# A change to a kernel

A Trainium2 kernel in raw Bass. Each change is traced through the code before it is run; then its result is given, and at the end why.

## The inputs

From the reference program:

~~~python
D_MODEL = 1024
BATCH = 1
SEQ = 256
DEPTH = 1
MEM_LEN = 256
DA_HEADS = 4
DA_HEAD_DIM = 64
DA_V_DIM = 2 * DA_HEAD_DIM
DA_QK_WIDTH = DA_HEADS * 2 * DA_HEAD_DIM
DA_WIDTH = DA_HEADS * DA_V_DIM
RW_HEADS = 4
RW_HEAD_DIM = 64
RW_WIDTH = RW_HEADS * RW_HEAD_DIM
RW_DECAY_LORA = 64
RW_AAA_LORA = 64
RW_GATE_LORA = 128
RW_COLS = 3 * RW_WIDTH + RW_DECAY_LORA + RW_AAA_LORA + RW_GATE_LORA
MEM_HEADS = 4
MEM_HEAD_DIM = 64
MEM_WIDTH = MEM_HEADS * MEM_HEAD_DIM
D_MIX = DA_WIDTH + RW_WIDTH + MEM_WIDTH
D_IN = 2 * DA_QK_WIDTH + DA_WIDTH + RW_COLS + MEM_WIDTH
Q_BLOCK = 128
N_GROUPS = 4
EXPERTS_PER_GROUP = 4
N_EXPERTS = N_GROUPS * EXPERTS_PER_GROUP
TOP_K_IN_GROUP = 2
D_EXPERT = 512
RMS_EPS = 1e-6
RW_GN_EPS = 64e-5
MASK_VALUE = -1e30
DEPTH_2 = 2
HEAD_DIM = 64
N_HEADS = D_MODEL // HEAD_DIM
A_HEADS = N_HEADS // 2
A_BRANCHES = ((128, 1), (512, 4), (2048, 16))
B_HEADS = N_HEADS - A_HEADS
B_Q_RANK = D_MODEL // 4
IDX_HEADS = 8
IDX_DIM = 32
TOPK_MAX = 256
def setup_inputs(seed=0):
    out = dict(first_inputs(seed))
    for name, value in second_inputs(seed + 1).items():
        if name != "x":
            out[name + "_2"] = value
    return out
def setup_inputs(seed=0):
    import zlib
    import numpy as np
    out = dict(_drawn_inputs(seed))
    spreads = {}
    factors = {'da_lambda_q2': 2.722,
     'da_lambda_k2': 22.514,
     'rw_w2': 22.561,
     'rw_k_k': 23.313,
     'rw_k_a': 3.92,
     'rw_gn_w': 18.435,
     'rw_gn_b': 29.231,
     'mem_norm': 7.357,
     'mem_q_norm': 7.652,
     'mem_k_norm': 8.0,
     'b_group_router': 15.965,
     'b_expert_router': 30.75,
     'final_g_2': 23.823,
     'hyb_cq_g_2': 49.007,
     'swa_sinks_2': 11.321,
     'da_q_norm': 8.0,
     'da_k_norm': 5.717,
     'da_lambda_q1': 46.376,
     'da_lambda_k1': 64.0,
     'da_subln': 6.274,
     'ffn_norm': 6.031,
     'norm_g_2': 2.695,
     'rel_bias_table_2': 3.867}
    for name, (base, spread) in spreads.items():
        noise = np.random.default_rng([zlib.crc32(name.encode()), seed]).standard_normal(out[name].shape)
        drawn = base * np.exp(spread * noise) if base else spread * noise
        out[name] = jnp.asarray(drawn.astype(out[name].dtype))
    for name, factor in factors.items():
        out[name] = (out[name] * factor).astype(out[name].dtype)
    return out
~~~

## The kernel

This version passes the check below. Parts that the changes do not touch are left out, as marked.

~~~python
from contextlib import ExitStack
import numpy as np
import concourse.bass as bass
from concourse import mybir
F32 = mybir.dt.float32
F32R = mybir.dt.float32r
I32 = mybir.dt.int32
ALU = mybir.AluOpType
ACT = mybir.ActivationFunctionType
AX = mybir.AxisListType
P = 128
S = 256
T = S // P
D = 1024
KD = D // P
HD = 64
SLOT_TILES = 3
SLOT = KD * SLOT_TILES * P
GU = 2 * KD * P
PIECES = {"a": (0, GU // 2), "b": (GU // 2, GU), "d": (GU, SLOT)}
PIECE_STEPS = {lo // (SLOT_TILES * P): part_ for part_, (lo, _) in PIECES.items()}
BIG = 1e30
GONE = -3e38
D_FF, D_EXPERT, N_EXPERTS = 2816, 512, 16
FF_TILES = D_FF // P
EXPERT_TILES = D_EXPERT // P
MOE_TILES = N_EXPERTS * EXPERT_TILES
GROUPS = 4
GROUP_TILES = MOE_TILES // GROUPS
N_RW, N_QKV, N_MEM, N_OUT, N_HYB, N_SWA = 3, 5, 2, 3, 8, 4
RW_TILES = (6, 7, 2, 3, 0, 1, 4, 5)
RW0 = 0
QKV0 = RW0 + N_RW
# ... lines 34 to 44 left out
N_SLOTS = FFD0 + FF_TILES
PCOL = {}
# ... lines 47 to 50 left out
PCOLS = sum(n for _, n in PCOL.values())
PROW = {}
for _name, _n in (("gn_w", 256), ("gn_b", 256), ("b_router", 20), ("sinks", 16), ("final_g", 1024)):
    PROW[_name] = sum(n for _, n in PROW.values()), _n
PROWS = sum(n for _, n in PROW.values())
SMALLW = {}
for _name, _n in (("w2a2", 256), ("g2", 256), ("router", 160), ("wq", 1536)):
    SMALLW[_name] = sum(n for _, n in SMALLW.values()), _n
SMALLWS = sum(n for _, n in SMALLW.values())
LEVELS = (1, 2, 4, 8, 16, 32, 64)
CONSTS = {}
# ... lines 62 to 65 left out
CONSTW = sum(n for _, n in CONSTS.values())
DA_SLOPES = [2.0 ** (-8.0 * (h + 1) / 4) for h in range(4)]
KAPPA = float(np.exp(-0.5))
LAM_INIT = 0.8 - 0.6
RMS_EPS = 1e-6
TOP_ROUNDS = S // 4 // 8
RW_GN_EPS = 64e-5
def block_program(nc, wstream, x_in, mem_in, pos_in, pos_cols_in, pcol_in, prow_in, smallw_in, const_in, table_in, bias_lookup_in,
                  bias_dram, out):
    ctx = ExitStack()
    with ctx:
        def sb(name, shape, dt=F32):
            return ctx.enter_context(nc.sbuf_tensor(name, shape, dt))
        sems = {}
        def S_(name):
            if name not in sems:
                sems[name] = ctx.enter_context(nc.semaphore(name))
            return sems[name]
        raw = sb("raw", [P, 2, SLOT])
        w_hi = sb("w_hi", [P, 2, SLOT], F32R)
        w_lo = sb("w_lo", [P, 2, SLOT], F32R)
# ... lines 87 to 100 left out
        ps = ctx.enter_context(nc.psum_tensor("ps", [P, 8, 512], F32))
        def at(kb, *shape):
            n = int(np.prod(shape))
            o = int(kb * 256)
            assert o + n <= arena_kb * 256
            v = arena[:, o:o + n]
            names = "abcd"[:len(shape)]
            if len(shape) > 1:
                v = v.rearrange(f"p ({' '.join(names)}) -> p {' '.join(names)}", **dict(zip(names[1:], shape[1:])))
            return v
        def part(table, of, name):
            o, n = table[name]
            return of[:, o:o + n]
        def pc(name):
            return part(PCOL, pcol, name)
        def pr(name):
            return part(PROW, prow, name)
        def cst(name):
            return part(CONSTS, const, name)
        def sw(name):
            return part(SMALLW, smallw, name)
        ident = cst("ident")
        taken = [0]
        def stats(n):
            o = taken[0]
            taken[0] += n
            assert taken[0] <= 256
            return stat[:, o:o + n]
# ... lines 129 to 131 left out
        minus_half = stats(2)
# ... lines 133 to 160 left out
        two = {name: at(8 + 2 * i if i < 8 else 16 + 2 * i, 2, S) for i, name in enumerate(
            ("sig", "cum", "cumx", "a", "kk0", "sq", "kkn", "kp", "b", "tmp", "e0", "e1", "e2"))}
        rw_ar = at(60, 2, T, 2, P)
        rw_b, rw_k, rw_rk = at(64, 2, S), at(66, 2, S), at(68, 2, S)
# ... lines 165 to 195 left out
        def rts(*shape):
            n = int(np.prod(shape))
            o = rt_taken[0]
            rt_taken[0] += n
            v = at(4, 1024)[:, o:o + n]
            return v if len(shape) == 1 else v.rearrange("p (a b) -> p a b", b=shape[1])
# ... lines 202 to 221 left out
        def n_dest(view, c):
            return lambda t, w: view[:, t, c:c + w]
# ... lines 224 to 244 left out
            n_first = [j for j, it in enumerate(tiles) if it[0] != "T"]
# ... lines 246 to 263 left out
        def side_job(n, t):
            return T * (n - QKV0) + t
# ... lines 266 to 286 left out
        DA_UNITS = 8
        QUAD = 4
        def pv_place(u):
            return ps[:, 6 + u // QUAD % 2, P * (u % QUAD):P * (u % QUAD) + P]
        def by_token(v, t):
            return v.rearrange("p (j t e) -> p j t e", t=T, e=P)[:, :, t, :]
        def g_of(i):
            return pc("norm_g")[:, 8 * i:8 * i + 8]
# ... lines 295 to 306 left out
        def turned(c, k):
            bank = 6 + k // 2 % 2 if c == 1 else 4 + k // 2
            return ps[:, bank, S * (k % 2):S * (k % 2) + S]
        ffs = [(MOE0, MOE_TILES, 0), (FFA0, FF_TILES, MOE_TILES), (FFB0, FF_TILES, MOE_TILES + FF_TILES),
               (FFC0, FF_TILES, MOE_TILES + 2 * FF_TILES), (FFD0, FF_TILES, MOE_TILES + 3 * FF_TILES)]
        def plus(value, i, per):
            return value if i is None else i * per + value
        def ff_loop(eng, tile, tiles, unroll=None):
            unroll = unroll or (EXPERT_TILES if tiles == MOE_TILES else 2)
            tile(0)
            tile(1)
            with eng.Fori(0, (tiles - 4) // unroll) as i:
                for j in range(unroll):
                    tile(2 + j, i, unroll)
            tile(tiles - 2)
            tile(tiles - 1)
        def group_tiles(eng, tile, flush):
            for g in range(GROUPS):
                ff_loop(eng, lambda f, i=None, per=0: tile(g, f, i, per), GROUP_TILES, EXPERT_TILES)
                if g % 2:
                    flush(g)
        block = ctx.enter_context(nc.Block())
        @block.sync
        def _(sp):
            def load(part_, slot, n, i=None):
                lo, hi = PIECES[part_]
                src = wstream[n, :, lo:hi] if i is None else wstream[bass.ds(2 * i + n, 1), :, lo:hi].rearrange(
                    "o p n -> (o p) n")
                if n >= 2:
                    sp.wait_ge(S_(f"hi_{part_}"), plus(n - 1, i, 2))
                    sp.wait_ge(S_(f"lo_{part_}"), plus(n - 1, i, 2))
                sp.dma_start(raw[:, slot, lo:hi], src).then_inc(S_(f"raw_{part_}{slot}"), 16)
            for t in range(T):
                sp.dma_start(x_res[:, t, :], x_in[P * t:P * t + P, :]).then_inc(S_(f"x_loaded{t}"), 16)
            for n in range(2):
                for part_ in PIECES:
                    load(part_, n, n)
            load("a", 0, 2)
            load("b", 0, 2)
# ... lines 346 to 355 left out
            sp.wait_ge(S_("out_written"), 16 * T)
        @block.gpsimd
        def _(pool):
            def inverse_rms(i):
                pool.wait_ge(S_("ssq_ready"), i + 1)
                if i:
                    pool.wait_ge(S_("xs_ready"), i)
                    pool.wait_ge(S_("xs1_ready"), i)
                nc.gpsimd.tensor_scalar(meansq, ssq, RMS_EPS, None, ALU.add).then_inc(S_("meansq_ready"), 1)
                pool.wait_ge(S_("meansq_ready"), i + 1)
                nc.gpsimd.tensor_tensor(rstd, meansq, minus_half, ALU.pow).then_inc(S_("rstd_ready"), 1)
            pool.dma_start(tab[0:34, :], table_in).then_inc(S_("tab_loaded"), 16)
            pool.dma_start(oh[0:34], bias_lookup_in).then_inc(S_("tab_loaded"), 16)
            nc.gpsimd.memset(minus_half, -0.5).then_inc(S_("pool_const"), 1)
            pool.wait_ge(S_("pool_const"), 1)
            inverse_rms(0)
            pool.wait_ge(S_("raw_d0"), 16)
            pool.dma_start(const[:, P:CONSTW], const_in[:, P:CONSTW]).then_inc(S_("const_loaded"), 16)
            at_wq, at_gain = SMALLW["wq"][0], PROW["final_g"][0]
            pool.dma_start(smallw[:, 0:at_wq], smallw_in[:, 0:at_wq]).then_inc(S_("smallw_loaded"), 16)
            pool.dma_start(prow[:, 0:at_gain], prow_in[0:at_gain].partition_broadcast(P)).then_inc(S_("prow_loaded"), 16)
            pool.dma_start(posi[:, 0:S], pos_in[0:1, :].rearrange("a s -> (a s)").partition_broadcast(P)
                           ).then_inc(S_("pos_loaded"), 16)
            pool.dma_start(posi[:, S:S + T], pos_cols_in).then_inc(S_("pos_loaded"), 16)
            pool.wait_ge(S_("l1t_ready"), 2)
            pool.wait_ge(S_("elem_done"), 1)
            for i, lvl in enumerate(LEVELS[1:]):
                if i >= 2:
                    pool.wait_ge(S_("inv_prod"), 2 * i - 2)
                m = cst("level_t")[:, P * (i + 1):P * (i + 2)].unsqueeze(1).broadcast_to([P, 8, P])
                nc.gpsimd.tensor_tensor(levt[i % 2], l1t, m, ALU.mult).then_inc(S_("lev_ready"), 1)
            pool.wait_ge(S_("inv_mm"), 2 * (len(LEVELS) - 1))
            pool.dma_start(mem_sb[:, :, :], mem_in.rearrange("(t p) d -> p t d", p=P)).then_inc(S_("mem_loaded"), 16)
            inverse_rms(1)
            pool.wait_ge(S_("att_scores"), 1)
            for v in range(2):
                row = vec_sb[0:16, v, P - 1:P]
                pool.dma_start(bias_dram[v], bass.AP(row.tensor, row.offset, [list(row.ap[0]), [-1, P], [1, 3 * P]])
                               ).then_inc(S_("vec_stored"), 16)
            pool.wait_ge(S_("att_out"), ATT1[1] // QUAD)
            pool.dma_start(smallw[:, at_wq:SMALLWS], smallw_in[:, at_wq:SMALLWS]).then_inc(S_("smallw_loaded"), 16)
            pool.dma_start(prow[:, at_gain:PROWS], prow_in[at_gain:PROWS].partition_broadcast(P)).then_inc(
                S_("prow_loaded"), 16)
            for i in (2, 3):
                inverse_rms(i)
            pool.wait_ge(S_("vec_stored"), 32)
            pool.wait_ge(S_("y_added"), 2)
            pool.dma_start(zb, bias_dram[0].rearrange("h p c -> p h c")).then_inc(S_("bias_loaded"), 16)
            inverse_rms(4)
            pool.wait_ge(S_("bias_loaded"), 16)
            pool.wait_ge(S_("key_mask"), T)
            for u in range(*ATT3):
                un = units[u]
                w = un["nk"] * P
                if u - ATT3[0] >= 2:
                    pool.wait_ge(S_("att_max"), u - 1)
                nc.gpsimd.tensor_tensor(bz[:, u % 2, :, 0:w], un["z"],
                                        smask[:, un["t"], 0:w].unsqueeze(1).broadcast_to([P, 2, w]), ALU.add
                                        ).then_inc(S_("att_bz"), 1)
            pool.wait_ge(S_("att_out"), ATT3[1] // QUAD)
# ... lines 416 to 420 left out
        def _(act):
            step = [0]
            def link(ins):
                step[0] += 1
                ins.then_inc(S_("act_step"), 1)
                act.wait_ge(S_("act_step"), step[0])
            def split_hi(n, part_, i=None, per=0):
                slot = n % 2
                lo, hi = PIECES[part_]
                if n >= 2:
                    act.wait_ge(S_(f"{part_}_used"), plus(n - 1, i, per))
                act.wait_ge(S_(f"raw_{part_}{slot}"), plus(16 * (n // 2 + 1), i, 8 * per))
                nc.scalar.activation(w_hi[:, slot, lo:hi], raw[:, slot, lo:hi], ACT.Copy).then_inc(
                    S_(f"hi_{part_}"), 1)
            def proj(n, evacuate=True):
                if n + 1 < N_SLOTS and n >= OUT0:
                    for part_ in PIECES:
                        split_hi(n + 1, part_)
                if not evacuate:
                    return
                act.wait_ge(S_("d_used"), n + 1)
                pair, n_first, places = psum_places(n)
                last = None
                groups = []
                for j, it, views in places:
                    if it[0] == "T":
                        groups.append((it[1], views[0]))
                    elif it[0] == "W":
                        groups += [(it[1][:, t, :], views[t][:, 0:8]) for t in range(T)]
                    else:
                        groups += [(it[1][:, t, it[2]:it[2] + P], views[t]) for t in range(T)]
                for dst, src in groups:
                    last = nc.scalar.activation(dst, src, ACT.Copy)
                last.then_inc(S_("evacuated"), 1)
            def split_all(n):
                for part_ in PIECES:
                    split_hi(n, part_)
            def side_out(n, t):
                act.wait_ge(*((S_("d_used"), n + 1) if t else (S_("side_psum"), n - QKV0 + 1)))
                tiles = side[n]
                for view in {id(v): v for v, _ in tiles}.values():
                    cols = [c for v, c in tiles if v is view]
                    j = [v is view for v, _ in tiles].index(True)
                    w = P * len(cols)
                    ins = nc.scalar.activation(view[:, t, cols[0]:cols[0] + w], ps[:, 6 + t, P * j:P * j + w], ACT.Copy)
                ins.then_inc(S_("side_out"), 1)
            def norm(c, wait=None):
                norm_squares(c, wait)
                norm_hi(c)
# ... lines 470 to 500 left out
            def exp_unit(u):
                un = units[u]
                w = un["nk"] * P
                act.wait_ge(S_("att_max"), u + 1)
                for m in range(2):
                    ins = nc.scalar.activation(se[:, u % 4, m, 0:w], se[:, u % 4, m, 0:w], ACT.Exp,
                                               bias=nmax[:, u % 4, m:m + 1], accum_out=den[:, u % 8, m:m + 1])
                ins.then_inc(S_("att_exp"), 1)
                if un["kind"] == "c" and u % QUAD == QUAD - 1:
                    at_ = u % 8 - (QUAD - 1)
                    act.wait_ge(S_("sink_max"), (u - ATT4[0]) // QUAD + 1)
                    nc.scalar.activation(esink[:, at_:at_ + QUAD], nsink, ACT.Exp).then_inc(S_("sink_exp"), 1)
            def evac_unit(u):
                un = units[u]
                nb = un["nk"] * (1 if un["kind"] == "da" else 2)
                act.wait_ge(S_("att_tr"), u + 1)
                if u >= 2:
                    act.wait_ge(S_("att_pv"), u - 1)
                nc.scalar.activation(pt[:, u % 2, 0:nb].rearrange("p b t -> p (b t)"), ps[:, 4 + u % 2, 0:nb * P],
                                     ACT.Copy).then_inc(S_("att_pt"), 1)
            def attention(u0, u1):
                for i in range(u0, u1 + 3):
                    if u0 <= i - 2 < u1:
                        evac_unit(i - 2)
                    if i < u1:
                        exp_unit(i)
            def feed_forward(n0, tiles, f0):
                def tile(f, i=None, per=0):
                    n = n0 + f
                    if n + 1 < N_SLOTS:
                        split_hi(n + 1, "a", i, per)
                        split_hi(n + 1, "b", i, per)
                    act.wait_ge(S_("b_used"), plus(n + 1, i, per))
                    if f0 + f >= 2:
                        act.wait_ge(S_("h_ready"), plus(f0 + f - 1, i, per))
                    nc.scalar.activation(silu[:, f % 2, :], ps[:, 4 + f % 2, 0:S], ACT.Silu).then_inc(
                        S_("silu_ready"), 1)
                    if n + 1 < N_SLOTS:
                        split_hi(n + 1, "d", i, per)
                ff_loop(act, tile, tiles)
            def gather(pair):
                for q in range(4):
                    act.wait_ge(S_("pick_psum"), 4 * pair + q + 1)
                    for k in (2 * q, 2 * q + 1):
                        ins = nc.scalar.activation(xT_hi[:, k, :], ps[:, 4 + q, S * (k % 2):S * (k % 2) + S],
                                                   ACT.Copy, scale=norms[3]["gain"][:, k:k + 1])
                    ins.then_inc(S_("pick_hi"), 1)
            def experts_by_group():
                gather(0)
                act.wait_ge(S_("sel_t_psum"), 1)
                nc.scalar.activation(sel_t.rearrange("p g s -> p (g s)"), ps[:, 0:2, :].rearrange("p b s -> p (b s)"),
                                     ACT.Copy)
                nc.scalar.activation(gate_pl, ps[:, 2, 0:16], ACT.Copy).then_inc(S_("places_ready"), 1)
                def h_hi_part(F, i=None, per=0):
                    b = F % 2
                    act.wait_ge(S_("ht_psum"), plus(F + 1, i, per))
                    if F >= 2:
                        act.wait_ge(S_("d_used"), plus(MOE0 + F - 1, i, per))
                    nc.scalar.activation(h_hi[:, b, 0:P], ps[:, 6 + b, 0:P], ACT.Copy).then_inc(S_("ht_hi"), 1)
                def evac(g):
                    act.wait_ge(S_("d_used"), MOE0 + GROUP_TILES * (g + 1))
                    nc.scalar.activation(y_grp[:, g, :], ps[:, 2 * (g % 2):2 * (g % 2) + 2, :].rearrange(
                        "p b s -> p (b s)"), ACT.Copy).then_inc(S_("y_grp_ready"), 1)
                def tile(g, f, i, per):
                    F = GROUP_TILES * g + f
# ... lines 566 to 578 left out
                def flush(g):
                    h_hi_part(GROUP_TILES * (g + 1) - 1)
                    evac(g)
                    if g == 1:
                        gather(1)
# ... lines 584 to 590 left out
            norm(0)
            split_all(RW0 + 1)
            proj(RW0)
            split_all(RW0 + 2)
            act.wait_ge(S_("rw_mixed"), 1)
            nc.scalar.activation(rw_tanh[0:64, :], rw_x[0:64, 6, :], ACT.Tanh)
            nc.scalar.activation(rw_sg, rw_x[:, 7, :], ACT.Sigmoid).then_inc(S_("rw_act_in"), 1)
            act.wait_ge(S_("lam_sum"), 1)
            act.wait_ge(S_("const_loaded"), 16)
            nc.scalar.activation(lame, ps[:, 0, 0:2], ACT.Exp).then_inc(S_("lam_exp"), 1)
            act.wait_ge(S_("vec_psum"), 1)
            nc.scalar.activation(vec_sb[0:16].rearrange("p v j -> p (v j)"),
                                 ps[0:16, 1:3, :].rearrange("p v j -> p (v j)"), ACT.Copy).then_inc(S_("vec_ready"), 1)
            proj(RW0 + 1)
            act.wait_ge(S_("rw_lora"), 1)
            for j in range(2):
                nc.scalar.activation(two["sig"][:, j, :], ps[:, 0, S * j:S * j + S], ACT.Sigmoid, bias=pc("w0")[:, j:j + 1])
            for j in range(2):
                ins = nc.scalar.activation(two["a"][:, j, :], ps[:, 1, S * j:S * j + S], ACT.Sigmoid,
                                           bias=pc("a0")[:, j:j + 1])
            ins.then_inc(S_("rw_sig"), 1)
            split_all(QKV0)
            proj(RW0 + 2)
            act.wait_ge(S_("rw_kksum"), 1)
            nc.scalar.activation(two["sq"].rearrange("p j s -> p (j s)"), ps[:, 3, :], ACT.Sqrt).then_inc(S_("rw_kknorm"), 1)
            nc.scalar.activation(g_tok.rearrange("p t s -> p (t s)"), ps[:, 2, :], ACT.Copy).then_inc(S_("g_ready"), 1)
            act.wait_ge(S_("rw_cum"), 1)
            for j in range(2):
                for c in range(T):
                    w = slice(P * c, P * c + P)
                    q = 2 * j + c
                    nc.scalar.activation(two["e1"][:, j, w], two["cum"][:, j, w], ACT.Exp, scale=-KAPPA,
                                         bias=mid[:, q:q + 1])
                    nc.scalar.activation(two["e2"][:, j, w], two["cum"][:, j, w], ACT.Exp, scale=KAPPA,
                                         bias=nmid[:, q:q + 1])
                    nc.scalar.activation(two["e0"][:, j, w], two["cumx"][:, j, w], ACT.Exp, scale=-KAPPA,
                                         bias=mid[:, q:q + 1])
            nc.scalar.activation(fac, fac, ACT.Exp, scale=-KAPPA).then_inc(S_("rw_exp"), 1)
            side_out(QKV0, 0)
            split_all(QKV0 + 1)
            side_out(QKV0, 1)
            act.wait_ge(S_("rw_tok"), 1)
            nc.scalar.activation(v_tok.rearrange("p t s -> p (t s)"), ps[:, 4, :], ACT.Copy)
            nc.scalar.activation(b_tok, ps[:, 5, 0:S], ACT.Copy)
            nc.scalar.activation(k_tok, ps[:, 5, S:2 * S], ACT.Copy)
            nc.scalar.activation(rk_sum.rearrange("p t h -> p (t h)"), ps[:, 3, 0:8], ACT.Copy).then_inc(S_("tok_ready"), 1)
            for c in range(T):
                act.wait_ge(S_("rw_gram"), c + 1)
                for i in range(2):
                    ins = nc.scalar.activation(
                        l1t[:, 4 * c + i:4 * c + 4:2, :],
                        ps[:, i, :].rearrange("p (j a t) -> p j a t", j=2, a=2)[:, :, 0, :], ACT.Copy)
                ins.then_inc(S_("l1t_ready"), 1)
                if c == 0:
                    split_all(QKV0 + 2)
                side_out(QKV0 + 1, c)
            side_out(QKV0 + 2, 0)
            for i in range(len(LEVELS) - 1):
                for g in range(T):
                    act.wait_ge(S_("inv_prod"), 2 * i + g + 1)
                    if i:
                        act.wait_ge(S_("inv_mm"), 2 * i - 1 + g)
                    nc.scalar.activation(prod[:, 4 * g:4 * g + 4].rearrange("p u t -> p (u t)"), ps[:, g, :], ACT.Copy
                                         ).then_inc(S_("prod_ready"), 1)
                if i < len(PIECES):
# ... lines 656 to 660 left out
            act.wait_ge(S_("rw_var"), 1)
            nc.scalar.activation(rw_st[:, 8:16], rw_st2[:, 0:8], ACT.Sqrt, bias=RW_GN_EPS, scale=1.0 / HD).then_inc(
                S_("rw_gnstd"), 1)
            side_out(QKV0 + 3, 1)
# ... lines 665 to 672 left out
            act.wait_ge(S_("qk_ss"), 1)
            nc.scalar.activation(hss[:, 0:32], hss[:, 0:32], ACT.Sqrt, bias=RMS_EPS, scale=1.0 / HD).then_inc(S_("qk_std"), 1)
            for t in range(T):
                side_out(MEM0 + 1, t)
            act.wait_ge(S_("head_ss"), 1)
            nc.scalar.activation(hss[:, 32:48], hss[:, 32:48], ACT.Sqrt, bias=RMS_EPS, scale=1.0 / HD).then_inc(
                S_("head_std"), 1)
            act.wait_ge(S_("qk_tr"), 1)
# ... lines 681 to 685 left out
            nc.scalar.activation(mqT.rearrange("p j s -> p (j s)"), ps[:, 4, :], ACT.Copy, scale=mqgain)
            nc.scalar.activation(mkT.rearrange("p j s -> p (j s)"), ps[:, 5, :], ACT.Copy, scale=pc("mem_k")).then_inc(
                S_("qk_ready"), 1)
            attention(*ATT1)
            act.wait_ge(S_("head_ss"), 2)
            nc.scalar.activation(hss[:, 0:8], hss[:, 0:8], ACT.Sqrt, bias=RMS_EPS, scale=1.0 / P).then_inc(
                S_("head_std"), 1)
            norm(2)
# ... lines 694 to 703 left out
            with act.Else():
                for b in range(8):
                    act.wait_ge(S_("gate_psum"), b + 1)
                    nc.scalar.activation(gate_b[:, 2 * b:2 * b + 2, :].rearrange("p e s -> p (e s)"), ps[:, b % 2, :],
                                         ACT.Copy).then_inc(S_("gate_ready"), 1)
                feed_forward(*ffs[0])
            act.wait_ge(S_("vec_stored"), 32)
# ... lines 711 to 715 left out
            act.wait_ge(S_("cq_ss"), 1)
            nc.scalar.activation(hss[:, 0:2], hss[:, 0:2], ACT.Sqrt, bias=RMS_EPS, scale=1.0 / S).then_inc(
                S_("head_std"), 1)
            act.wait_ge(S_("cq_tr"), 1)
# ... lines 720 to 723 left out
            nc.scalar.activation(h_qbT.rearrange("p j s -> p (j s)"), ps[:, 5:7, :].rearrange("p b s -> p (b s)"), ACT.Copy)
            nc.scalar.activation(qiT.rearrange("p j s -> p (j s)"), ps[:, 7, :], ACT.Copy).then_inc(S_("qb_ready"), 1)
            for t in range(T):
                act.wait_ge(S_("idx_psum"), t + 1)
# ... lines 728 to 756 left out
        def _(dve):
            step = [0]
            tt, ts, stt = nc.vector.tensor_tensor, nc.vector.tensor_scalar, nc.vector.scalar_tensor_tensor
            def link(ins):
                step[0] += 1
                ins.then_inc(S_("dve_step"), 1)
                dve.wait_ge(S_("dve_step"), step[0])
            def split_lo(n, part_, i=None, per=0):
                slot = n % 2
                lo, hi = PIECES[part_]
                dve.wait_ge(S_(f"hi_{part_}"), plus(n + 1, i, per))
                tt(w_lo[:, slot, lo:hi], raw[:, slot, lo:hi], w_hi[:, slot, lo:hi].bitcast(F32), ALU.subtract
                   ).then_inc(S_(f"lo_{part_}"), 1)
            def split_all(n):
                for part_ in PIECES:
                    split_lo(n, part_)
            def proj(n, residual=False):
                if n + 1 < N_SLOTS:
                    split_all(n + 1)
                if residual:
                    dve.wait_ge(S_("d_used"), n + 1)
                    pair, n_first, places = psum_places(n)
                    w = len(places) * P
                    c = places[0][1][2]
                    for t in range(T):
                        ins = tt(x_res[:, t, c:c + w], ps[:, pair + t, 0:w], x_res[:, t, c:c + w], ALU.add)
                    ins.then_inc(S_("evacuated"), 1)
            def norm(c):
                norm_scale(c)
                norm_lo(c)
            def norm_scale(c):
                n = norms[c]
                if n["norm"]:
                    dve.wait_ge(S_("rstd_ready"), normed[c] + 1)
                    ts((mem_sb if c == 1 else scaled)[:, 0, :], n["src"][:, 0, :], rstd[:, 0:1], None, ALU.mult).then_inc(
                        S_("xs_ready"), 1)
            def norm_lo(c):
                n = norms[c]
                if c == 0:
                    split_lo(0, "a")
                for q in range(4):
                    if c == 0 and q in (1, 3):
                        split_lo(0, "b" if q == 1 else "d")
                    dve.wait_ge(S_("xt_hi"), 4 * c + q + 1)
                    for k in (2 * q, 2 * q + 1):
                        ins = stt(xT_lo[:, k, :], turned(c, k), n["gain"][:, k:k + 1], xT_hi[:, k, :].bitcast(F32),
                                  ALU.mult, ALU.subtract)
                    ins.then_inc(S_("xt_lo"), 1)
            def max_unit(u):
# ... lines 806 to 822 left out
                link(ins)
                nc.vector.tensor_reduce(nmax[:, r], dst, AX.X, ALU.max, negate=True).then_inc(S_("att_max"), 1)
                if un["kind"] == "c" and r == QUAD - 1:
                    dve.wait_ge(S_("att_max"), u + 1)
# ... lines 827 to 832 left out
            def combine_unit(u):
                w, r = units[u]["nk"] * P, u % 4
                dve.wait_ge(S_("att_exp"), u + 1)
                link(nc.vector.reciprocal(rden[:, u % 2], den[:, u % 8]))
                link(tt(nlam1, rden[:, u % 2, 1:2], nlam, ALU.mult))
                link(ts(se[:, r, 0, 0:w], se[:, r, 0, 0:w], rden[:, u % 2, 0:1], None, ALU.mult))
                stt(se[:, r, 0, 0:w], se[:, r, 1, 0:w], nlam1, se[:, r, 0, 0:w], ALU.mult, ALU.add).then_inc(
                    S_("att_comb"), 1)
# ... lines 841 to 864 left out
            def attention(u0, u1, rounds=()):
                for i in range(u0, u1 + 4):
                    if i < u1:
                        max_unit(i)
                    if u0 <= i - 1 < u1 and units[i - 1]["kind"] == "da":
                        combine_unit(i - 1)
                    for r in rounds[2 * (i - u0):2 * (i - u0) + 2] if i < u1 else rounds[2 * (u1 - u0):]:
                        top_round(*r)
                    if i >= u1:
                        rounds = ()
                    if u0 <= i - 4 < u1 and (i - 4) % QUAD == QUAD - 1:
                        out_quad(i - 4)
            def top_round(t, r):
                w = P * (t + 1)
                s_ = sc[:, t, 0:w]
                src = s_ if r == 0 else scw[:, 0:w]
                link(nc.vector.max(m8, src))
                link(nc.vector.match_replace(scw[:, 0:w], m8, src, GONE))
                if r == TOP_ROUNDS - 1:
                    link(tt(smask[:, t, 0:w], scw[:, 0:w], s_, ALU.is_equal))
                    ts(smask[:, t, 0:w], smask[:, t, 0:w], -BIG, None, ALU.mult).then_inc(S_("key_mask"), 1)
            def feed_forward(n0, tiles, f0, index):
                gated = index == 0
                def tile(f, i=None, per=0):
# ... lines 889 to 904 left out
                    dve.wait_ge(S_("h_full"), plus(f0 + f + 1, i, per))
                    tt(h_lo[:, b, :], h32[:, b, :], h_hi[:, b, :].bitcast(F32), ALU.subtract).then_inc(S_("h_ready"), 1)
                    if n + 1 < N_SLOTS:
                        split_lo(n + 1, "d", i, per)
# ... lines 909 to 915 left out
            def gather(pair):
                for q in range(4):
                    dve.wait_ge(S_("pick_hi"), 4 * pair + q + 1)
                    for k in (2 * q, 2 * q + 1):
                        ins = stt(xT_lo[:, k, :], ps[:, 4 + q, S * (k % 2):S * (k % 2) + S],
                                  norms[3]["gain"][:, k:k + 1], xT_hi[:, k, :].bitcast(F32), ALU.mult, ALU.subtract)
                    ins.then_inc(S_("pick_lo"), 1)
            def experts_by_group():
# ... lines 924 to 930 left out
                def h_lo_part(F, i=None, per=0):
                    b = F % 2
                    dve.wait_ge(S_("ht_hi"), plus(F + 1, i, per))
                    tt(h_lo[:, b, 0:P], ps[:, 6 + b, 0:P], h_hi[:, b, 0:P].bitcast(F32), ALU.subtract).then_inc(
                        S_("h_ready"), 1)
                def tile(g, f, i, per):
                    F = GROUP_TILES * g + f
# ... lines 938 to 954 left out
                def flush(g):
                    h_lo_part(GROUP_TILES * (g + 1) - 1)
                    if g == 1:
                        gather(1)
# ... lines 959 to 966 left out
            dve.wait_ge(S_("pcol_loaded"), 16)
            ts(qgain, pc("da_q"), HD ** -0.5, None, ALU.mult)
            ts(mqgain, pc("mem_q"), HD ** -0.5, None, ALU.mult)
            nc.vector.memset(mixgain[:, 4:8], 1.0)
            nc.vector.memset(onegain, 1.0)
            for h in range(4):
                ts(mixgain[:, h:h + 1], pc("subln"), 1.0 - LAM_INIT, None, ALU.mult)
            tt(lamp, pc("lam_q"), pc("lam_k"), ALU.mult).then_inc(S_("setup_done"), 1)
            norm(0)
            split_all(RW0 + 1)
            def shift(*tiles):
                for i, k in enumerate(tiles):
                    tt(rw_d[:, i, 1:S], rw_x[:, k, 0:S - 1], rw_x[:, k, 1:S], ALU.subtract)
                    ins = ts(rw_d[:, i, 0:1], rw_x[:, k, 0:1], -1.0, None, ALU.mult)
                link(ins)
                for i, k in enumerate(tiles):
                    ins = stt(rw_x[:, k, :], rw_d[:, i, :], pc("mu")[:, k:k + 1], rw_x[:, k, :], ALU.mult, ALU.add)
                return ins
            dve.wait_ge(S_("evacuated"), evac_until(RW0))
            shift(6, 7).then_inc(S_("rw_mixed"), 1)
            dve.wait_ge(S_("rw_mixed"), 1)
            link(shift(2))
            split_all(RW0 + 2)
            dve.wait_ge(S_("evacuated"), evac_until(RW0 + 1))
            link(shift(3))
            r_, k_ = rw_x[:, 0:2, :], rw_x[:, 2:4, :]
            for j in range(2):
                ins = ts(two["kk0"][:, j, :], k_[:, j, :], pc("k_k")[:, j:j + 1], None, ALU.mult)
            link(ins)
            tt(two["sq"], two["kk0"], two["kk0"], ALU.mult).then_inc(S_("rw_kksq"), 1)
            link(shift(0, 1))
            split_all(QKV0)
            dve.wait_ge(S_("lam_exp"), 1)
            link(tt(nlam, lame[:, 1:2], lame[:, 0:1], ALU.subtract))
            link(ts(nlam, nlam, -LAM_INIT, None, ALU.add))
            dve.wait_ge(S_("rw_sig"), 1)
            for j in range(2):
                for c in range(T):
                    w = slice(P * c, P * c + P)
                    ins = nc.vector.tensor_tensor_scan(two["cum"][:, j, w], cst("ones"), two["sig"][:, j, w], 0.0,
                                                       ALU.mult, ALU.add)
            link(ins)
            tt(two["cumx"], two["cum"], two["sig"], ALU.subtract)
            half = P // 2 - 1
            for j in range(2):
                for c in range(T):
                    q = 2 * j + c
                    m = two["cum"][:, j, P * c + half:P * c + half + 1]
                    ts(mid[:, q:q + 1], m, KAPPA, None, ALU.mult)
                    ts(nmid[:, q:q + 1], m, -KAPPA, None, ALU.mult)
                link(tt(fac[:, j:j + 1], two["cum"][:, j, P - 1:P], two["cum"][:, j, half:half + 1], ALU.subtract))
                ins = tt(fac[:, j:j + 1], fac[:, j:j + 1], two["cum"][:, j, P + half:P + half + 1], ALU.add)
            ins.then_inc(S_("rw_cum"), 1)
            dve.wait_ge(S_("evacuated"), evac_until(RW0 + 2))
            link(shift(4, 5))
            dve.wait_ge(S_("rw_kknorm"), 1)
            link(ts(two["sq"], two["sq"], 1e-12, None, ALU.max))
            link(nc.vector.reciprocal(two["tmp"], two["sq"]))
            tt(two["kkn"], two["kk0"], two["tmp"], ALU.mult)
            for j in range(2):
                ins = ts(two["kp"][:, j, :], two["a"][:, j, :], 1.0, pc("k_a")[:, j:j + 1], ALU.subtract, ALU.mult)
            link(ins)
            link(stt(two["kp"], two["kp"], 1.0, k_, ALU.add, ALU.mult))
            for j in range(2):
                stt(rw_rk[:, j, :], r_[:, j, :], pc("r_k")[:, j:j + 1], two["kp"][:, j, :], ALU.mult, ALU.mult)
            link(tt(two["b"], two["kkn"], two["a"], ALU.mult))
            dve.wait_ge(S_("rw_exp"), 1)
            for c in range(T):
                w = slice(P * c, P * c + P)
                tt(rw_ar[:, :, c, 0, :], two["kkn"][:, :, w], two["e0"][:, :, w], ALU.mult)
                tt(rw_ar[:, :, c, 1, :], r_[:, :, w], two["e1"][:, :, w], ALU.mult)
            tt(rw_b, two["b"], two["e2"], ALU.mult)
            tt(rw_k, two["kp"], two["e2"], ALU.mult).then_inc(S_("elem_done"), 1)
            split_all(QKV0 + 1)
            for c in range(T):
                if c:
                    split_all(QKV0 + 2)
                dve.wait_ge(S_("rw_gram"), c + 1)
                for a_bank, i in ((2, 0), (2, 1), (0, 0), (0, 1)):
                    u = slice(4 * c + i, 4 * c + 4, 2)
                    if (a_bank, i) == (0, 0):
                        dve.wait_ge(S_("l1t_ready"), c + 1)
                    def masked(dst, bank, a, mask):
                        src = ps[:, bank, :].rearrange("p (j a t) -> p j a t", j=2, a=2)[:, :, a, :]
                        return tt(dst[:, u, :], src, cst(mask).unsqueeze(1).broadcast_to([P, 2, P]), ALU.mult)
                    if a_bank == 2:
                        masked(l2t, 2 + i, 0, "strict_t")
                        masked(m2t, 2 + i, 1, "lower_t")
                        tt(inv[:, u, :], ps[:, 4 + i, 0:2 * P].rearrange("p (j t) -> p j t", j=2),
                           cst("level1").unsqueeze(1).broadcast_to([P, 2, P]), ALU.mult)
                    else:
                        ins = masked(m1t, i, 1, "lower_t")
                ins.then_inc(S_("gram_masked"), 1)
            dve.wait_ge(S_("gram_masked"), T)
            eye8 = ident.unsqueeze(1).broadcast_to([P, 8, P])
            tt(inv, eye8, inv, ALU.subtract)
            dve.wait_ge(S_("l1t_ready"), 2)
            link(tt(invt, l1t, cst("level_t")[:, 0:P].unsqueeze(1).broadcast_to([P, 8, P]), ALU.mult))
            for g in range(T):
                v = invt[:, 4 * g:4 * g + 4]
                tt(v, eye8[:, 0:4], v, ALU.subtract).then_inc(S_("inv_ready"), 1)
            for i in range(len(LEVELS) - 1):
                for g in range(T):
                    dve.wait_ge(S_("inv_mm"), 2 * i + g + 1)
                    for mat, bank in ((inv, 2), (invt, 4)):
                        if mat is invt or i < len(LEVELS) - 2:
                            v = mat[:, 4 * g:4 * g + 4].rearrange("p u t -> p (u t)")
                            ins = tt(v, v, ps[:, bank + g, :], ALU.subtract)
                    ins.then_inc(S_("inv_ready"), 1)
                if i < len(PIECES):
                    split_lo(QKV0 + 3, "abd"[i])
            for c in range(T):
                dve.wait_ge(S_("rw_rhs"), c + 1)
# ... lines 1080 to 1082 left out
                dve.wait_ge(S_("rw_u"), c + 1)
                ts(u_sb, ps[:, 2, 0:4 * HD].rearrange("p (h e) -> p h e", h=4), -1.0, None, ALU.mult).then_inc(
                    S_("u_ready"), 1)
                if c == 0:
# ... lines 1087 to 1186 left out
            def wide(v, n):
                return v.unsqueeze(2).broadcast_to([P, T, n])
# ... lines 1189 to 1200 left out
            for m, hot in ((rt_m1, rt_h1), (rt_m2, rt_h2)):
# ... lines 1202 to 1206 left out
                link(stt(rt_em, hot, -3 * BIG, rt_em, ALU.mult, ALU.add))
            tt(rt_d21, rt_m2, rt_m1, ALU.subtract).then_inc(S_("route_top"), 1)
            dve.wait_ge(S_("cum_psum"), 1)
            link(nc.vector.tensor_copy(rt_cum.rearrange("p a b -> p (a b)"), ps[:, 2, 0:12]))
# ... lines 1211 to 1281 left out
        def _(pe):
            mm = nc.tensor.matmul
            def mm3(out_, stat_, mov, start, stop):
                a = mm(out_, stat_[0], mov[0], start=start, stop=False)
                b = mm(out_, stat_[0], mov[1], start=False, stop=False)
                c = mm(out_, stat_[1], mov[0], start=False, stop=stop)
                return a, b, c
            def flip(out_, in_):
                return nc.tensor.transpose(out_, in_, ident)
            steady = xT_hi.rearrange("p k s -> p (k s)")
            def keep_busy(out_, n):
                for _ in range(n):
                    mm(out_, xT_hi[:, 0, 0:P], steady[:, 0:out_.shape[1]], start=True, stop=True)
# ... lines 1295 to 1318 left out
            def transposed(c, k):
                if c is not None and k % 2 == 0:
                    pe.wait_ge(S_("xt_lo"), 4 * c + k // 2 + 1)
            def proj(n, c=None):
                q = proj_index[n]
                if q >= 2:
                    pe.wait_ge(S_("evacuated"), q - 1)
                pair, n_first, places = psum_places(n)
                s = n % 2
                wv = [w[:, s, :].rearrange("p (k c) -> p k c", k=KD) for w in (w_hi, w_lo)]
                jobs = []
                if n_first:
                    c0, w = n_first[0] * P, len(n_first) * P
                    for t in range(T):
                        jobs.append([(ps[:, pair + t, 0:w], [x[:, k, P * t:P * t + P] for x in (xT_hi, xT_lo)],
                                      [v[:, k, c0:c0 + w] for v in wv]) for k in range(KD)])
                for j, it, views in places:
                    if it[0] == "T":
                        jobs.append([(views[0], [v[:, k, P * j:P * j + P] for v in wv],
                                      [x[:, k, :] for x in (xT_hi, xT_lo)]) for k in range(KD)])
                for i, job in enumerate(jobs):
                    for k, (o, st, mv) in enumerate(job):
                        if not i and k in PIECE_STEPS:
                            for half in ("hi", "lo"):
                                pe.wait_ge(S_(f"{half}_{PIECE_STEPS[k]}"), n + 1)
                        transposed(None if i else c, k)
                        last = mm3(o, st, mv, k == 0, k == KD - 1)
                last[0].then_inc(S_("a_used"), 1)
                last[1].then_inc(S_("b_used"), 1)
                last[2].then_inc(S_("d_used"), 1)
# ... lines 1349 to 1366 left out
            def scores_unit(u):
                un = units[u]
                w, t = un["nk"] * P, un["t"]
                if u >= 2:
                    pe.wait_ge(S_("att_max"), u - 1)
                for m in range(2):
                    o = slice(HD * m, HD * m + HD)
                    ins = mm(ps[:, 2 * (u % 2) + m, 0:w], un["q"][o, P * t:P * t + P], un["k"][o, 0:w], start=True,
                             stop=True)
                ins.then_inc(S_("att_scores"), 1)
            def trans_unit(u):
                un = units[u]
                da = un["kind"] == "da"
                pe.wait_ge(S_("att_comb" if da else "att_exp"), u + 1)
                if u >= 2:
                    pe.wait_ge(S_("att_pt"), u - 1)
                for m in range(1 if da else 2):
                    for kb in range(un["nk"]):
                        b = m * un["nk"] + kb
                        ins = flip(ps[:, 4 + u % 2, P * b:P * b + P], se[:, u % 4, m, P * kb:P * kb + P])
                ins.then_inc(S_("att_tr"), 1)
# ... lines 1388 to 1401 left out
            def attention(u0, u1):
                for i in range(u0, u1 + 3):
                    if i < u1:
                        scores_unit(i)
                    if u0 <= i - 2 < u1:
                        trans_unit(i - 2)
                    if u0 <= i - 3 < u1:
                        pv_unit(i - 3)
            def feed_forward(n0, tiles, f0, call):
# ... lines 1411 to 1424 left out
                def tile(f, i=None, per=0):
# ... lines 1426 to 1430 left out
                    for g in range(2):
                        if not g or not by_k:
                            for part_ in "ab" if by_k else "ab"[g]:
                                pe.wait_ge(S_(f"hi_{part_}"), plus(n + 1, i, per))
                                pe.wait_ge(S_(f"lo_{part_}"), plus(n + 1, i, per))
                        for k in range(KD):
                            transposed(None if f or g else call, k)
# ... lines 1438 to 1449 left out
            def gather(pair):
                for q in range(4):
                    for k in (2 * q, 2 * q + 1):
                        for t in range(T):
                            ins = mm(ps[:, 4 + q, S * (k % 2):S * (k % 2) + S], scaled[:, t, P * k:P * k + P],
                                     sel[:, t, S * pair:S * pair + S], start=t == 0, stop=t == T - 1)
                    ins.then_inc(S_("pick_psum"), 1)
            def experts_by_group():
# ... lines 1458 to 1468 left out
                def turn(F, i=None, per=0):
                    pe.wait_ge(S_("h_full"), plus(F + 1, i, per))
                    flip(ps[:, 6 + F % 2, 0:P], h32[:, F % 2, 0:P]).then_inc(S_("ht_psum"), 1)
# ... lines 1472 to 1485 left out
                def tile(g, f, i, per):
                    F = GROUP_TILES * g + f
# ... lines 1488 to 1492 left out
                    for k in range(KD):
                        if f == 0 and g % 2 == 0 and k % 2 == 0:
                            pe.wait_ge(S_("pick_lo"), 4 * (g // 2) + k // 2 + 1)
                        if k % (KD // 2) == 0:
                            part_ = "b" if k else "a"
                            if k and (g % 2 or f):
                                turn(F - 1, i, per)
                            pe.wait_ge(S_(f"hi_{part_}"), plus(n + 1, i, per))
                            pe.wait_ge(S_(f"lo_{part_}"), plus(n + 1, i, per))
                        *_, ins = mm3(ps[:, 4 + b, 0:2 * P],
                                      [x[:, k, P * (g % 2):P * (g % 2) + P] for x in (xT_hi, xT_lo)],
# ... lines 1504 to 1509 left out
                def flush(g):
                    F = GROUP_TILES * (g + 1) - 1
                    turn(F)
                    down(F, False, True)
                    if g == 1:
                        gather(1)
# ... lines 1516 to 1550 left out
            side_proj(QKV0, 1)
            pe.wait_ge(S_("elem_done"), 1)
            pe.wait_ge(S_("evacuated"), evac_until(RW0 + 2))
            for j in range(2):
# ... lines 1555 to 1749 left out
def _tiles(w, n):
    return [w[:, P * j:P * j + P].reshape(KD, P, P).transpose(1, 0, 2) for j in range(n)]
def _projection_slots(out, at, tiles):
    for i, tile in enumerate(tiles):
        view = out[at + i // SLOT_TILES].reshape(P, KD, SLOT_TILES * P)
        view[:, :, P * (i % SLOT_TILES):P * (i % SLOT_TILES) + P] = tile
def _ff_slots(out, at, gate, up, down, by_k=False):
    n = gate.shape[1] // P
    v = out[at:at + n]
    for g, w in enumerate((gate, up)):
        pair = v[:, :, 0:GU].reshape(n, P, KD, 2, P)[:, :, :, g] if by_k else v[:, :, 0:GU].reshape(n, P, 2, KD, P)[:, :, g]
        pair[...] = w.reshape(KD, P, n, P).transpose(2, 1, 0, 3)
    v[:, :, GU:] = down.reshape(n, P, D)
def _columns(a, n):
    return a.reshape(n, P).T
def _bucket(d):
    d = np.maximum(d, 0)
    large = 16 + (np.log(np.maximum(d, 1).astype(np.float32) / np.float32(16)) / np.float32(np.log(128.0))
                  * np.float32(16)).astype(np.int32)
    return np.where(d < 16, d, np.minimum(large, 31))
def _constants():
    c = np.zeros((P, CONSTW), np.float32)
    def put(name, v):
        o, n = CONSTS[name]
        c[:, o:o + n] = v
# ... lines 1775 to 1778 left out
    def level(m, row, col):
        return (row // (2 * m) == col // (2 * m)) & (row % (2 * m) >= m) & (col % (2 * m) < m)
# ... lines 1781 to 1787 left out
    put("desc16", np.tile(np.arange(16, 0, -1), T)[None, :])
    put("iota", np.arange(P)[None, :])
    put("desc4", np.tile(np.arange(4, 0, -1), T)[None, :])
    return c
def _bias_lookup():
    d = 255 - np.arange(512)
    v = np.zeros((34, 2, 512), np.float32)
    v[_bucket(d), :, np.arange(512)] = 1.0
    count = ((d <= 128).astype(int) + (d % 4 == 0) + (d % 16 == 0)) * (d >= 0)
    v[32, 0] = np.where(count > 0, np.log(np.maximum(count, 1)), -BIG)
    v[33, 0] = np.where(d >= 0, 0.0, -BIG)
    v[32:34, 1] = np.where((d >= 0) & (d < P), 0.0, -BIG)
    return v
def kernel(**inputs):
# ... lines 1802 to 1830 left out
    def put(name, v):
        at, n = PCOL[name]
        pcol[:v.shape[0], at:at + n] = v
# ... lines 1834 to 1859 left out
    for name, v in arrays.items():
        v = _np.ascontiguousarray(v)
        feed[f"in_{name}"] = v
        args.append(nc.dram_tensor(f"in_{name}", v.shape, _mybir.dt.from_np(v.dtype), kind="ExternalInput").ap())
    args.append(nc.dram_tensor("bias_tiles", (2, 16, P, 3 * P), F32, kind="Internal").ap())
    args.append(nc.dram_tensor("out", (S, D), F32, kind="ExternalOutput").ap())
# ... lines 1866 to 1869 left out
~~~

## The check

Each version is built for the chip and then run in the instruction-level simulator with its race detector on. The run must end, and the outputs must be finite and agree with the reference within bounds. A version can fail by a data race, a semaphore race, a deadlock, NaN or inf, wrong values, a read of memory that it has not written, or a refusal by the build. The simulator fills memory that was never written with NaN and refuses most reads of bytes that still belong to an earlier tile.

## Change 1, to the kernel above

~~~diff
--- before.py
+++ after.py
@@ -377,6 +377,16 @@
             pool.dma_start(posi[:, 0:S], pos_in[0:1, :].rearrange("a s -> (a s)").partition_broadcast(P)
                            ).then_inc(S_("pos_loaded"), 16)
             pool.dma_start(posi[:, S:S + T], pos_cols_in).then_inc(S_("pos_loaded"), 16)
+            for part_, (lo, hi) in PIECES.items():
+                pool.wait_ge(S_(f"hi_{part_}"), QKV0 + 1)
+                pool.wait_ge(S_(f"lo_{part_}"), QKV0)
+                nc.gpsimd.tensor_tensor(w_lo[:, QKV0 % 2, lo:hi], raw[:, QKV0 % 2, lo:hi],
+                                        w_hi[:, QKV0 % 2, lo:hi].bitcast(F32), ALU.subtract).then_inc(S_(f"lo_{part_}"), 1)
+            pool.wait_ge(S_("rw_kknorm"), 1)
+            nc.gpsimd.tensor_scalar(two["sq"], two["sq"], 1e-24, None, ALU.max).then_inc(S_("kk_floor"), 1)
+            pool.wait_ge(S_("kk_floor"), 1)
+            nc.gpsimd.tensor_tensor(two["tmp"], two["sq"], minus_half.unsqueeze(2)[:, :, 0:1].broadcast_to([P, 2, S]),
+                                    ALU.pow).then_inc(S_("rw_kkinv"), 1)
             pool.wait_ge(S_("l1t_ready"), 2)
             pool.wait_ge(S_("elem_done"), 1)
             for i, lvl in enumerate(LEVELS[1:]):
@@ -612,7 +622,7 @@
             split_all(QKV0)
             proj(RW0 + 2)
             act.wait_ge(S_("rw_kksum"), 1)
-            nc.scalar.activation(two["sq"].rearrange("p j s -> p (j s)"), ps[:, 3, :], ACT.Sqrt).then_inc(S_("rw_kknorm"), 1)
+            nc.scalar.activation(two["sq"].rearrange("p j s -> p (j s)"), ps[:, 3, :], ACT.Copy).then_inc(S_("rw_kknorm"), 1)
             nc.scalar.activation(g_tok.rearrange("p t s -> p (t s)"), ps[:, 2, :], ACT.Copy).then_inc(S_("g_ready"), 1)
             act.wait_ge(S_("rw_cum"), 1)
             for j in range(2):
@@ -995,7 +1005,6 @@
             link(ins)
             tt(two["sq"], two["kk0"], two["kk0"], ALU.mult).then_inc(S_("rw_kksq"), 1)
             link(shift(0, 1))
-            split_all(QKV0)
             dve.wait_ge(S_("lam_exp"), 1)
             link(tt(nlam, lame[:, 1:2], lame[:, 0:1], ALU.subtract))
             link(ts(nlam, nlam, -LAM_INIT, None, ALU.add))
@@ -1019,25 +1028,28 @@
             ins.then_inc(S_("rw_cum"), 1)
             dve.wait_ge(S_("evacuated"), evac_until(RW0 + 2))
             link(shift(4, 5))
-            dve.wait_ge(S_("rw_kknorm"), 1)
-            link(ts(two["sq"], two["sq"], 1e-12, None, ALU.max))
-            link(nc.vector.reciprocal(two["tmp"], two["sq"]))
-            tt(two["kkn"], two["kk0"], two["tmp"], ALU.mult)
             for j in range(2):
                 ins = ts(two["kp"][:, j, :], two["a"][:, j, :], 1.0, pc("k_a")[:, j:j + 1], ALU.subtract, ALU.mult)
             link(ins)
             link(stt(two["kp"], two["kp"], 1.0, k_, ALU.add, ALU.mult))
             for j in range(2):
                 stt(rw_rk[:, j, :], r_[:, j, :], pc("r_k")[:, j:j + 1], two["kp"][:, j, :], ALU.mult, ALU.mult)
+            dve.wait_ge(S_("rw_exp"), 1)
+            for c in range(T):
+                w = slice(P * c, P * c + P)
+                tt(rw_ar[:, :, c, 1, :], r_[:, :, w], two["e1"][:, :, w], ALU.mult)
+            tt(rw_k, two["kp"], two["e2"], ALU.mult)
+            dve.wait_ge(S_("rw_kkinv"), 1)
+            link(tt(two["kkn"], two["kk0"], two["tmp"], ALU.mult))
             link(tt(two["b"], two["kkn"], two["a"], ALU.mult))
             dve.wait_ge(S_("rw_exp"), 1)
             for c in range(T):
                 w = slice(P * c, P * c + P)
                 tt(rw_ar[:, :, c, 0, :], two["kkn"][:, :, w], two["e0"][:, :, w], ALU.mult)
-                tt(rw_ar[:, :, c, 1, :], r_[:, :, w], two["e1"][:, :, w], ALU.mult)
-            tt(rw_b, two["b"], two["e2"], ALU.mult)
-            tt(rw_k, two["kp"], two["e2"], ALU.mult).then_inc(S_("elem_done"), 1)
-            split_all(QKV0 + 1)
+            tt(rw_b, two["b"], two["e2"], ALU.mult).then_inc(S_("elem_done"), 1)
+            for part_ in PIECES:
+                dve.wait_ge(S_(f"lo_{part_}"), QKV0 + 1)
+                split_lo(QKV0 + 1, part_)
             for c in range(T):
                 if c:
                     split_all(QKV0 + 2)
~~~

### Trace

1. Hunks in order.
 - Pool gains, after the `posi` DMAs, three subtracts into `w_lo[:, QKV0 % 2, lo:hi]` that increment `lo_a`, `lo_b` and `lo_d`.
 - Pool also gains a max on `two["sq"]` (`kk_floor`) and a pow into `two["tmp"]` (`rw_kkinv`).
 - ACT: the evacuation of `ps[:, 3, :]` into `two["sq"]` becomes `Copy` instead of `Sqrt`.
 - DVE loses `split_all(QKV0)`.
 - DVE loses the wait on `rw_kknorm`, the max and the reciprocal. The r/e1 half of `rw_ar` and `rw_k` move before the new wait on `rw_kkinv`, `elem_done` moves to the `rw_b` product, and the split of slot `QKV0 + 1` gets waits on `lo_*`.

2. Numbers for the weight split. `N_RW = 3`, `RW0 = 0`, so `QKV0 = 3` and the slot is 3 % 2 = 1. Pool waits for `hi_a >= 4` and `lo_a >= 3`. ACT's `split_hi(n)` calls for n = 0, 1, 2, 3 make `hi` 4 exactly at n = 3. DVE's calls for n = 0, 1, 2 make `lo` 3. Pool therefore makes it 4, the same count that the removed call made.

3. Can two engines incrementing `lo_*` satisfy each other's waits? Pool's increment follows `lo >= 3`, which only the three DVE increments can give, because DVE's next one is behind `dve.wait_ge(S_(f"lo_{part_}"), QKV0 + 1)`, that is 4. DVE's fourth own increment, to 5, comes after Pool's. Later DVE splits follow in program order. SP's load of n = 4 waits for `lo >= 3` and n = 5 waits for `lo >= 4`; each value has one possible set of increments. That closes the semaphore question for all three parts.

4. Is `w_lo` slot 1 free when Pool writes? Its last readers are the matmuls of n = 1. ACT's `split_hi(3, ...)` waits for `{part_}_used >= 2`, put on the last three matmuls of n = 1. For `a`, `last[0]` precedes two matmuls, but these belong to k = 7, in piece `d`. `d_used` is on `last[2]`. The Trainium skill's TensorE page says matmuls complete in program order. Pool's wait on `hi >= 4` inherits this. DVE's older write for n = 1 is covered by `lo >= 3`.

5. Is `raw` slot 1 stable while Pool reads it? The overwrite is the load of n = 5, behind `hi >= 4` and `lo >= 4`. The second is Pool's own completion increment. DVE's next write of `w_lo` slot 1 is n = 5, behind `hi >= 6`, hence behind `used >= 4`, which needs PE to have used n = 3. Nothing overlaps.

6. Legality on Pool. All operands are SBUF; the PSUM source stays with ACT. The outputs are F32R, as on DVE, and the subtract reads `w_hi` through a bitcast to F32. The Trainium skill does not say that an fp32r output is barred on Pool. The shared port lock with DVE can delay one engine, not corrupt data.

7. Pool queue position. The next original item was the wait for `l1t_ready >= 2`, far later. All constant and position DMAs are issued before the new waits. Does anything cycle? `hi >= 4` needs ACT's `split_all(QKV0)`, after `rw_lora` and `rw_sig`; DVE reaches its part of that without Pool (`shift(6, 7)`, `split_all(RW0 + 2)`). `rw_kknorm` needs `rw_kksum`, which rests on `rw_kksq`, incremented before DVE's new wait. PE's proj of n = 2 needs `lo >= 3`, from DVE. PE's use of n = 3 needs Pool, which by then waits only on ACT and DVE work already described. The part of PE around `rw_kksum` is left out; nothing printed makes it depend on `rw_kkinv`.

8. DVE's path to `rw_kkinv`. DVE waits `rw_sig`, posts `rw_cum`, waits `evacuated`, then `rw_exp`, then `rw_kkinv`. ACT issues `rw_kknorm` before waiting for `rw_cum`, so Pool starts independently of DVE's new wait. No cycle.

9. Arithmetic. Before: 1 / max(sqrt(s), 1e-12). Now: max(s, 1e-24) ** -0.5, the same function; 1e-24 is a normal fp32 value. Does the floor see the sum itself? ACT's `Copy` carries s unchanged, so yes. `minus_half` is [P, 2]; `unsqueeze(2)` gives [P, 2, 1], broadcast to [P, 2, 256], matching `two["sq"]`. Its memset is waited for with `pool_const`.

10. Ordering in the chain. ACT writes `sq` and posts `rw_kknorm`; Pool waits 1, maxes in place, posts and waits `kk_floor`, pows, posts `rw_kkinv`; DVE waits it before reading `tmp`. PE's earlier read of `sq` precedes `rw_kksum`, which ACT waits for. Each edge has a semaphore.

11. DVE's reordered products. `rw_ar[:, :, c, 1, :]` reads `r_` (linked by `shift(0, 1)`) and `e1`, after `rw_exp`. `rw_k` reads `kp`, closed by `link(stt(two["kp"] ...))`, and `e2`. `kkn` is now linked before `b`, and `b` is linked before `rw_b`. `kkn` feeds the c = 0 and c = 1 halves after that link. `elem_done` sits on the last DVE instruction of the group, and the VectorE queue is FIFO, so earlier products are covered.

12. Waits lost. Dropping `rw_kknorm` on DVE lets `kp` and `rw_rk` be written before the `sq` evacuation is known done; everything later is behind `rw_exp`, which ACT issues after it. Does `kp` (22 to 24 KiB) or `rw_rk` (68 to 70) share bytes with something PE still reads, such as `rw_sg`? The arena lines are left out. Likewise `tmp` (34 to 36) is now written by Pool possibly during DVE's `shift(4, 5)`; whether `rw_d` lies there is not printed. Among printed views none overlap: `two` takes 8 to 24 and 32 to 42, and `rw_ar` through `rw_rk` take 60 to 70. No finding follows.

13. Dropping `split_all(QKV0)` removes DVE's wait on `hi >= 4`. ACT posts that after `rw_sig`. What DVE now does without it (`nlam`, scans) reads only `lam_exp` and `rw_sig` results, both waited for explicitly.

14. Weighing. No printed line gives a fault. The riskiest new access is Pool's write of `w_lo` slot 1, with its shared `lo_*` counts, closed by `pool.wait_ge(S_(f"hi_{part_}"), QKV0 + 1)`, by Pool's wait for `lo >= 3` and by DVE's wait for `lo >= 4`. What remains is a hidden arena alias of `tmp`, `kp` or `rw_rk`, which would show as a data race. The forecast is a pass.

Verdict before the run: it passes the check (chance of passing: 81 in 100).

### Result

The version passed the check. It also gave the right result on a Trainium2 chip.

## Why change 1 passed

A near version failed with a semaphore race:

~~~text
SemaphoreRace: Pool (I-152) increments semaphore 109:lo_a from 3 to 4 and is not ordered after SP (I-11804)'s wait for it >= 3, which can be met by DVE (I-2495) (incremented it to 3) and also by this update: on hardware the wait may pass after either.
~~~

From that version to this one:

~~~diff
--- before.py
+++ after.py
@@ -380,4 +380,5 @@
             for part_, (lo, hi) in PIECES.items():
                 pool.wait_ge(S_(f"hi_{part_}"), QKV0 + 1)
+                pool.wait_ge(S_(f"lo_{part_}"), QKV0)
                 nc.gpsimd.tensor_tensor(w_lo[:, QKV0 % 2, lo:hi], raw[:, QKV0 % 2, lo:hi],
                                         w_hi[:, QKV0 % 2, lo:hi].bitcast(F32), ALU.subtract).then_inc(S_(f"lo_{part_}"), 1)
~~~

The change moves one subtract per piece from DVE to Pool, so `lo_a`, `lo_b` and `lo_d` are now incremented by two engines. DVE makes the counts 1, 2 and 3, and Pool makes 4. SP waits on the same counts: `load` of n = 4 waits for `plus(n - 1, i, 2)`, which is 3.

`pool.wait_ge(S_(f"lo_{part_}"), QKV0)` holds Pool's increment until DVE's third has landed, so the wait for 3 can be met only by DVE. In the other direction, `dve.wait_ge(S_(f"lo_{part_}"), QKV0 + 1)` holds DVE's next increment until Pool has made 4.

The near version lacks only the Pool wait. Its message says Pool's step from 3 to 4 "is not ordered after SP (I-11804)'s wait for it >= 3", which DVE (I-2495) or Pool could meet. Pool was behind `hi_a` >= 4 alone, and that orders nothing against DVE's split for n = 2. SP could then refill `raw` slot 0 while DVE still had n = 2 to read. That harm on a chip is likely, not run.

The rule, that a wait must not be open to different increments, comes from the message. The passing version's right result on a chip is reported.

The trace in hindsight. Step 3 decided it: Pool's increment follows `lo >= 3`, DVE's next follows 4, and SP's loads of n = 4 and n = 5 wait for 3 and 4. Recounted, these hold.

Step 13 is false in "reads only lam_exp and rw_sig results": the scans also read `cst("ones")`, loaded by DMA. ACT's `act.wait_ge(S_("const_loaded"), 16)` before `lam_exp` covers it, so the conclusion stands.

Step 12 left a hidden arena alias of `tmp`, `kp` or `rw_rk` open. The pass shows no race there in the simulator. Step 7 rested on left-out PE code around `rw_kksum`, and the finished run settles that there is no deadlock. Step 6 left the F32R output on Pool unsupported, and the build and the chip run accepted it.

To carry over. When one increment of a counted semaphore moves to another engine, check that it is ordered after the increments that make the previous count, or after every wait for that count, and that the old engine's next increment is ordered in the same way against it, so that each wait by a third engine can be met by one set of increments only.
